# A change to a kernel

A Trainium2 kernel in Tile for eight cores. Each change is traced through the code before it is run; then its result is given, and at the end why.

## The inputs

From the reference program:

~~~python
D_MODEL = 2048
BATCH = 1
SEQ = 512
DEPTH = 1
CONV_WIDTH = D_MODEL // 2
CONV_KERNEL = 31
SSM_WIDTH = D_MODEL // 2
SSM_GROUP = 16
SSM_GROUPS = SSM_WIDTH // SSM_GROUP
SSM_STATE = 64
N_BRANCHES = 2
IN_WIDTH = 2 * CONV_WIDTH + SSM_WIDTH + N_BRANCHES * D_MODEL
PEER_HEADS = 8
PEER_KEYS = 128
PEER_EXPERTS = PEER_KEYS * PEER_KEYS
PEER_QDIM = 256
PEER_HALF = PEER_QDIM // 2
PEER_TOPK = 16
PEER_TOKEN_BLOCK = 128
RMS_EPS = 1e-6
LN_EPS = 1e-5
DT_MIN = 1e-3
DT_MAX = 1e-1
kernel_name = "hybrid_conv_s5_peer_block"
~~~

The reference program's inputs, by name, type and shape, before any split over the cores:

~~~text
x: bfloat16 [1, 512, 2048]
norm_mix: bfloat16 [1, 2048]
w_in: bfloat16 [1, 2048, 7168]
b_gate: bfloat16 [1, 4096]
conv_w_dw: bfloat16 [1, 31, 1024]
conv_b_dw: bfloat16 [1, 1024]
conv_ln_g: bfloat16 [1, 1024]
conv_ln_b: bfloat16 [1, 1024]
conv_w_out: bfloat16 [1, 1024, 2048]
ssm_a_re: bfloat16 [1, 64, 64]
ssm_a_im: bfloat16 [1, 64, 64]
ssm_log_dt: bfloat16 [1, 64]
ssm_b_re: bfloat16 [1, 64, 64, 16]
ssm_b_im: bfloat16 [1, 64, 64, 16]
ssm_c_re: bfloat16 [1, 64, 16, 64]
ssm_c_im: bfloat16 [1, 64, 16, 64]
ssm_d: bfloat16 [1, 1024]
ssm_w_val: bfloat16 [1, 1024, 2048]
ssm_w_gate: bfloat16 [1, 1024, 2048]
w_out: bfloat16 [1, 2048, 2048]
norm_ffn: bfloat16 [1, 2048]
peer_w_q: bfloat16 [1, 2048, 2048]
peer_sub_keys: bfloat16 [1, 8, 2, 128, 128]
peer_u: bfloat16 [1, 16384, 2048]
peer_v: bfloat16 [1, 16384, 2048]
norm_final: bfloat16 [2048]
~~~

## The kernel

This version passes the check below. Parts that the changes do not touch are left out, as marked.

~~~python
import math
import concourse.bass as bass
import concourse.tile as tile
from concourse import mybir
F32 = mybir.dt.float32
BF = mybir.dt.bfloat16
I32 = mybir.dt.int32
ALU = mybir.AluOpType
ACTF = mybir.ActivationFunctionType
AX = mybir.AxisListType
ALL = ("core_a", "core_b", "hbm")
GROUPS = [list(range(8))]
def input_shard_spec():
    c2 = (None, None, ALL)
    c1 = (None, ALL)
    return {
# ... lines 17 to 23 left out
        "ssm_log_dt": c1,
# ... lines 25 to 27 left out
        "ssm_c_im": (None, ALL, None, None),
        "ssm_d": c1,
        "ssm_w_val": c2,
        "ssm_w_gate": c2,
        "w_out": c2,
        "norm_ffn": c1,
        "peer_w_q": c2,
        "peer_sub_keys": (None, ALL, None, None, None),
        "peer_u": (None, ALL, None),
        "peer_v": (None, ALL, None),
    }
def kernel(tc, ins, outs):
    nc = tc.nc
    out = outs[0]
    pid = nc.partition_id()
    from contextlib import ExitStack
    st = ExitStack()
    with st:
        big = st.enter_context(tc.tile_pool(name="big", bufs=1))
        cst = st.enter_context(tc.tile_pool(name="cst", bufs=1))
        wk = st.enter_context(tc.tile_pool(name="wk", bufs=1))
        ps = st.enter_context(tc.tile_pool(name="ps", bufs=1, space=bass.MemoryType.PSUM))
# ... lines 50 to 56 stand in the diff
            return wk.tile(shape or [128, 512], dt, name="work", tag="work", bufs=6)
        def ag(o, i, pattern="R p f -> S p R f", rearr=False):
            with tc.collective(replica_groups=GROUPS, shared_outs=[o], sems=1) as cc:
                (recv,) = cc.sems
                kw = {"rearrange": pattern} if rearr else {"repeat": pattern}
                inc = cc.remote_dma_broadcast_einops(o, i, remote_sem=recv, **kw)
                cc.wait_inc(recv, inc, acquire=[o])
        V, S, T, G = nc.vector, nc.scalar, nc.tensor, nc.gpsimd
        identb = cst.tile([128, 128], BF, name="identb")
        identf = cst.tile([128, 128], F32, name="identf")
        onesf = cst.tile([128, 128], F32, name="onesf")
        G.memset(identf[:], 1.0)
        G.affine_select(out=identf[:], in_=identf[:], pattern=[[-1, 128]], compare_op=ALU.is_equal,
                        fill=0.0, base=0, channel_multiplier=1)
        V.tensor_copy(identb[:], identf[:])
# ... lines 72 to 92 stand in the diff
        vrow(49, 1, ins["conv_ln_b"][:, :])
        vrow(50, 1, ins["ssm_d"][:, :])
        bgv = ins["b_gate"][0].rearrange("(b k p) -> b k p", b=2, p=128)
        vrow(51, 2, bgv[0, bass.ds(pid * 2, 2), :])
        vrow(53, 2, bgv[1, bass.ds(pid * 2, 2), :])
# ... lines 98 to 122 stand in the diff
        xo = B("xo", [128, 4, 256], BF, 157696)
        nc.sync.dma_start(out=xo[:], in_=xv[:, :, bass.ds(pid * 256, 256)])
        w_out = B("w_out", [128, 16, 256], BF, 94208)
        nc.sync.dma_start(out=w_out[:], in_=ins["w_out"][0].rearrange("(k p) n -> p k n", p=128))
        w_q = B("w_q", [128, 16, 256], BF, 102400)
# ... lines 128 to 157 stand in the diff
        G.tensor_tensor(rs[:], rs[:], nh[:], op=ALU.pow)
# ... lines 159 to 172 stand in the diff
        gg = work()
        V.tensor_tensor(gg[:], pg[:], rrep[:], op=ALU.mult)
        S.activation(gg[:], gg[:], ACTF.Sigmoid)
        glu = cst.tile([128, 544], BF, name="glu")
        V.memset(glu[:, 0:30], 0.0)
        V.tensor_tensor(glu[:, 30:542], ga[:], gg[:], op=ALU.mult)
        pu = proj(256)
# ... lines 180 to 200 stand in the diff
        lam = cst.tile([128, 2, 4], F32, name="lam")
        for g2 in range(2):
            V.tensor_copy(lam[g2 * 64:(g2 + 1) * 64],
                          pa_t[g2 * 64:(g2 + 1) * 64].rearrange("p i (P g) -> p i P g", g=2)[:, :, :, g2])
        dt_ = cst.tile([128, 4], F32, name="dt_")
        S.activation(dt_[:], ldt[:], ACTF.Exp)
        adt = cst.tile([128, 2, 4], F32, name="adt")
        V.tensor_tensor(adt[:, 0], lam[:, 0], dt_[:], op=ALU.mult)
        V.tensor_tensor(adt[:, 1], lam[:, 1], dt_[:], op=ALU.mult)
        turn = cst.tile([128, 4], F32, name="turn")
        V.tensor_scalar(turn[:], adt[:, 1], 1.0 / (2 * math.pi), None, op0=ALU.mult)
        MAGIC = 12582912.0
        TWO_PI = 6.2831850
        iok = cst.tile([128, 64], F32, name="iok")
        G.iota(iok[:], pattern=[[1, 64]], base=0, channel_multiplier=0, allow_small_or_imprecise_dtypes=True)
        npow = 9
        def sincos(dst_c, dst_s, ang, tmp):
            for dst, sh in ((dst_s, 0.0), (dst_c, 0.25)):
                V.tensor_scalar(tmp, ang, sh, None, op0=ALU.add)
                V.tensor_scalar(dst, tmp, MAGIC, None, op0=ALU.add)
                V.tensor_scalar(dst, dst, MAGIC, None, op0=ALU.subtract)
                V.tensor_tensor(tmp, tmp, dst, op=ALU.subtract)
                S.activation(dst, tmp, ACTF.Sin, scale=TWO_PI)
        angk = cst.tile([128, 4, npow], F32, name="angk")
        V.tensor_tensor(angk[:], turn[:].unsqueeze(2).broadcast_to([128, 4, npow]),
                        iok[:, 0:npow].unsqueeze(1).broadcast_to([128, 4, npow]), op=ALU.mult)
        tmpk = cst.tile([128, 4, npow], F32, name="tmpk")
        ck = cst.tile([128, 4, npow], F32, name="ck")
        sk = cst.tile([128, 4, npow], F32, name="sk")
        sincos(ck[:], sk[:], angk[:], tmpk[:])
        mk = cst.tile([128, 4, npow], F32, name="mk")
        V.tensor_tensor(mk[:], adt[:, 0].unsqueeze(2).broadcast_to([128, 4, npow]),
                        iok[:, 0:npow].unsqueeze(1).broadcast_to([128, 4, npow]), op=ALU.mult)
        S.activation(mk[:], mk[:], ACTF.Exp)
        V.tensor_tensor(ck[:], ck[:], mk[:], op=ALU.mult)
        V.tensor_tensor(sk[:], sk[:], mk[:], op=ALU.mult)
        hs = cst.tile([128, 8, 4], F32, name="hs")
        V.tensor_scalar(hs[:, 0], turn[:], 0.5, None, op0=ALU.mult)
        V.tensor_scalar(hs[:, 1], hs[:, 0], MAGIC, None, op0=ALU.add)
        V.tensor_scalar(hs[:, 1], hs[:, 1], MAGIC, None, op0=ALU.subtract)
        V.tensor_tensor(hs[:, 0], hs[:, 0], hs[:, 1], op=ALU.subtract)
        S.activation(hs[:, 0], hs[:, 0], ACTF.Sin, scale=TWO_PI)
# ... lines 243 to 245 left out
        V.tensor_scalar(hs[:, 1], mk[:, :, 1], -1.0, None, op0=ALU.add)
        V.tensor_tensor(hs[:, 0], hs[:, 0], hs[:, 1], op=ALU.add)
        V.tensor_tensor(hs[:, 1], lam[:, 0], lam[:, 0], op=ALU.mult)
        V.tensor_tensor(hs[:, 2], lam[:, 1], lam[:, 1], op=ALU.mult)
        V.tensor_tensor(hs[:, 1], hs[:, 1], hs[:, 2], op=ALU.add)
        V.reciprocal(hs[:, 1], hs[:, 1])
        V.tensor_tensor(hs[:, 2], hs[:, 0], lam[:, 0], op=ALU.mult)
        V.tensor_tensor(hs[:, 3], sk[:, :, 1], lam[:, 1], op=ALU.mult)
        V.tensor_tensor(hs[:, 2], hs[:, 2], hs[:, 3], op=ALU.add)
        V.tensor_tensor(hs[:, 2], hs[:, 2], hs[:, 1], op=ALU.mult)
        V.tensor_tensor(hs[:, 3], sk[:, :, 1], lam[:, 0], op=ALU.mult)
        V.tensor_tensor(hs[:, 4], hs[:, 0], lam[:, 1], op=ALU.mult)
        V.tensor_tensor(hs[:, 3], hs[:, 3], hs[:, 4], op=ALU.subtract)
        V.tensor_tensor(hs[:, 3], hs[:, 3], hs[:, 1], op=ALU.mult)
        wkr = cst.tile([128, 4, 8], F32, name="wkr")
        wki = cst.tile([128, 4, 8], F32, name="wki")
        frb = hs[:, 2].unsqueeze(2).broadcast_to([128, 4, 8])
        fib = hs[:, 3].unsqueeze(2).broadcast_to([128, 4, 8])
        t8 = cst.tile([128, 4, 8], F32, name="t8")
        V.tensor_tensor(wkr[:], ck[:, :, 0:8], frb, op=ALU.mult)
        V.tensor_tensor(t8[:], sk[:, :, 0:8], fib, op=ALU.mult)
        V.tensor_tensor(wkr[:], wkr[:], t8[:], op=ALU.subtract)
        V.tensor_tensor(wki[:], ck[:, :, 0:8], fib, op=ALU.mult)
        V.tensor_tensor(t8[:], sk[:, :, 0:8], frb, op=ALU.mult)
        V.tensor_tensor(wki[:], wki[:], t8[:], op=ALU.add)
        bm = cst.tile([128, 2, 4, 32], F32, name="bm")
        G.memset(bm[:], 0.0)
        for g2 in range(2):
            V.tensor_copy(bm[g2 * 64:(g2 + 1) * 64, :, :, g2 * 16:(g2 + 1) * 16], braw[g2 * 64:(g2 + 1) * 64])
        cm = cst.tile([128, 2, 4, 32], F32, name="cm")
        G.memset(cm[:], 0.0)
        for i in range(2):
            pct = tpb([128, 128])
            T.transpose(pct[:], craw[:, i].rearrange("p d n -> p (d n)"), identb[:])
            for g2 in range(2):
                V.tensor_copy(cm[g2 * 64:(g2 + 1) * 64, i, :, g2 * 16:(g2 + 1) * 16],
# ... lines 282 to 309 stand in the diff
                tp = tpb([128, 4, 128])
# ... lines 311 to 317 stand in the diff
                         start=(comp == 0), stop=(comp == 1), tile_position=(0, 32 * P))
        KT = B("KT", [128, 8, 128], BF, 13824)
        G.memset(KT[:], 0.0)
        for P in range(4):
            V.tensor_copy(KT[32 * P:32 * P + 32, :, 32 * P:32 * P + 32], pk[32 * P:32 * P + 32])
        dsk = cst.tile([128, 128], BF, name="dsk")
        V.tensor_scalar(dsk[:], identf[:], vec[:, 50:51], None, op0=ALU.mult)
        cosT = B("cosT", [128, 4, 64], F32, 15872)
        sinT = B("sinT", [128, 4, 64], F32, 16896)
        turn8 = cst.tile([128, 4], F32, name="turn8")
        V.tensor_scalar(turn8[:], turn[:], 8.0, None, op0=ALU.mult)
        t8r = cst.tile([128, 4], F32, name="t8r")
        V.tensor_scalar(t8r[:], turn8[:], MAGIC, None, op0=ALU.add)
        V.tensor_scalar(t8r[:], t8r[:], MAGIC, None, op0=ALU.subtract)
        V.tensor_tensor(turn8[:], turn8[:], t8r[:], op=ALU.subtract)
        angc = work(shape=[128, 4, 64])
        V.tensor_tensor(angc[:], turn8[:].unsqueeze(2).broadcast_to([128, 4, 64]),
                        iok[:].unsqueeze(1).broadcast_to([128, 4, 64]), op=ALU.mult)
        tmpc = work(shape=[128, 4, 64])
        sincos(cosT[:], sinT[:], angc[:], tmpc[:])
        r8 = B("r8", [128, 2, 4, 64], F32, 17920)
        V.memset(r8[:], 1.0)
        for comp in range(2):
            V.tensor_tensor(r8[:, comp], r8[:, comp], mk[:, :, 8:9].broadcast_to([128, 4, 64]), op=ALU.mult)
        V.memset(r8[:, :, :, 0:1], 0.0)
        pm = cst.tile([128, 4], F32, name="pm")
# ... lines 344 to 353 stand in the diff
        cosb = cosT[:]
        sinb = sinT[:]
        ta = work(shape=[128, 2, 4, 64])
        tb = work(shape=[128, 2, 4, 64])
        xt = work(shape=[128, 2, 4, 64])
        for comp in range(2):
            V.tensor_tensor(ta[:, comp], px[:, comp], cosb, op=ALU.mult)
            V.tensor_tensor(tb[:, comp], px[:, comp], sinb, op=ALU.mult)
        V.tensor_tensor(xt[:, 0], ta[:, 0], tb[:, 1], op=ALU.add)
        V.tensor_tensor(xt[:, 1], ta[:, 1], tb[:, 0], op=ALU.subtract)
        wst = work(shape=[128, 2, 4, 64])
        V.tensor_tensor_scan(wst[:].rearrange("p a b c -> p (a b c)"), r8[:].rearrange("p a b c -> p (a b c)"),
                             xt[:].rearrange("p a b c -> p (a b c)"), 0.0, op0=ALU.mult, op1=ALU.add)
        ta2 = work(shape=[128, 2, 4, 64])
        tb2 = work(shape=[128, 2, 4, 64])
        for comp in range(2):
            V.tensor_tensor(ta2[:, comp], wst[:, comp], cosb, op=ALU.mult)
            V.tensor_tensor(tb2[:, comp], wst[:, comp], sinb, op=ALU.mult)
        spv = cst.tile([128, 2, 4, 68], BF, name="spv")
# ... lines 373 to 379 stand in the diff
            for j in range(8):
                for comp in range(2):
                    T.matmul(py[32 * P:32 * P + 32, j, :], XC[:, comp, j + 1, P, :], spv[:, comp, P, 0:64],
                             start=False, stop=False,
                             tile_position=(0, 32 * P), skip_group_check=True)
        T.matmul(py[:], dsk[:], ujm[:], start=False, stop=True)
        z = cst.tile([128, 512], BF, name="z")
        S.activation(z[:].rearrange("p (c j) -> p j c", j=8), py[:], ACTF.Gelu_apprx_tanh)
        zT = B("zT", [128, 8, 512], BF, 126976 + 8192)
        ag(zT[:], z[:])
        sts = cst.tile([128, 8], F32, name="sts")
        V.tensor_reduce(sts[:], sta[:].rearrange("p r f -> p f r"), axis=AX.X, op=ALU.add)
        V.tensor_scalar(sts[:], sts[:], 1.0 / 1024, None, op0=ALU.mult)
        mu = sts[:, 0:4]
        m2 = cst.tile([128, 2, 4], F32, name="m2")
        V.tensor_tensor(m2[:, 0], mu, mu, op=ALU.mult)
        V.tensor_tensor(m2[:, 0], sts[:, 4:8], m2[:, 0], op=ALU.subtract)
        V.tensor_scalar(m2[:, 0], m2[:, 0], 0.0, 1e-5, op0=ALU.max, op1=ALU.add)
        G.tensor_tensor(m2[:, 0], m2[:, 0], nh[:], op=ALU.pow)
        V.scalar_tensor_tensor(m2[:, 1], mu, -1.0, m2[:, 0], op0=ALU.mult, op1=ALU.mult)
        rl = rep_rows(m2[:, 0])
        ml = rep_rows(m2[:, 1])
        V.tensor_tensor(y[:], y[:], rl[:], op=ALU.mult)
        V.tensor_tensor(y[:], y[:], ml[:], op=ALU.add)
        ys = cst.tile([128, 512], BF, name="ys")
        S.activation(ys[:], y[:], ACTF.Silu, scale=vec[:, 48:49], bias=vec[:, 49:50])
# ... lines 406 to 416 stand in the diff
            for tt in range(4):
                T.transpose(tp[:, tt * 128:(tt + 1) * 128], xo[:, tt, j * 128:(j + 1) * 128], identb[:])
            S.copy(xr[:, j], tp[:])
        keysT = cst.tile([128, 2, 128], F32, name="keysT")
        tpk = tpb([128, 2, 128])
        for c in range(2):
            T.transpose(tpk[:, c], kraw[:, c], identb[:])
# ... lines 424 to 467 stand in the diff
        ag(st2a[:], st2[:])
        rs2 = cst.tile([128, 4], F32, name="rs2")
        V.tensor_reduce(rs2[:], st2a[:].rearrange("p r (a b) -> p b r a", a=2), axis=AX.XY, op=ALU.add)
        V.tensor_scalar(rs2[:], rs2[:], 1.0 / 2048, 1e-6, op0=ALU.mult, op1=ALU.add)
        G.tensor_tensor(rs2[:], rs2[:], nh[:], op=ALU.pow)
        rrep2 = cst.tile([128, 512], F32, name="rrep2")
# ... lines 474 to 480 stand in the diff
        pq = [acc(), acc()]
        for jj in range(2):
            for c in range(2):
                for r in range(8):
                    T.matmul(pq[c][:], w_q[:, 2 * r + jj, c * 128:(c + 1) * 128], x1gT[jj][:, r, :],
                             start=(jj == 0 and r == 0), stop=(jj == 1 and r == 7))
        qT = B("qT", [128, 2, 512], F32, 122880)
        for c in range(2):
# ... lines 489 to 512 stand in the diff
        top = cst.tile([128, 4, 2, 16], F32, name="top")
        for tt in range(4):
            for c in range(2):
                V.max(top[:, tt, c, 0:8], sS[:, tt, c])
                s2 = wk.tile([128, 128], F32, name="s2", tag="s2", bufs=2)
                V.match_replace(s2[:], top[:, tt, c, 0:8], sS[:, tt, c], -3.0e38)
                V.max(top[:, tt, c, 8:16], s2[:])
        idi = cst.tile([128, 4, 2, 16], I32, name="idi")
        V.tensor_scalar(idi[:], top[:].bitcast(I32), 127, None, op0=ALU.bitwise_and)
        idf = cst.tile([128, 4, 2, 16], BF, name="idf")
        V.tensor_copy(idf[:], idi[:])
        cand = cst.tile([128, 4, 50], F32, name="cand")
        o = 0
        for a, na, nb in segs:
            V.tensor_tensor(cand[:, :, o:o + na * nb].rearrange("p t (a b) -> p t a b", a=na),
                            top[:, :, 0, a:a + na].unsqueeze(3).broadcast_to([128, 4, na, nb]),
                            top[:, :, 1, 0:nb].unsqueeze(2).broadcast_to([128, 4, na, nb]), op=ALU.add)
            o += na * nb
        cI = cand[:].bitcast(I32)
        V.scalar_tensor_tensor(cI, cI, -256, codes[:].unsqueeze(1).broadcast_to([128, 4, 50]),
                               op0=ALU.bitwise_and, op1=ALU.bitwise_or)
        best = cst.tile([128, 4, 16], F32, name="best")
        for tt in range(4):
            V.max(best[:, tt, 0:8], cand[:, tt])
            c2 = wk.tile([128, 50], F32, name="c2", tag="c2", bufs=2)
            V.match_replace(c2[:], best[:, tt, 0:8], cand[:, tt], -3.0e38)
            V.max(best[:, tt, 8:16], c2[:])
        ab = cst.tile([128, 2, 4, 16], I32, name="ab")
        bI = best[:].bitcast(I32)
        V.tensor_scalar(ab[:, 0], bI, 4, 15, op0=ALU.logical_shift_right, op1=ALU.bitwise_and)
        V.tensor_scalar(ab[:, 1], bI, 15, None, op0=ALU.bitwise_and)
        abf = cst.tile([128, 2, 4, 16], BF, name="abf")
        V.tensor_copy(abf[:], ab[:])
        negm = cst.tile([128, 4], F32, name="negm")
        V.tensor_scalar(negm[:], best[:, :, 0], -1.0, None, op0=ALU.mult)
        ex = cst.tile([128, 4, 16], F32, name="ex")
        zz = cst.tile([128, 4], F32, name="zz")
        for tt in range(4):
            S.activation(ex[:, tt], best[:, tt], ACTF.Exp, bias=negm[:, tt:tt + 1], accum_out=zz[:, tt:tt + 1])
        V.reciprocal(zz[:], zz[:])
        pl = cst.tile([128, 4, 3, 16], BF, name="pl")
        V.tensor_tensor(pl[:, :, 2], ex[:], zz[:].unsqueeze(2).broadcast_to([128, 4, 16]), op=ALU.mult)
        for c in range(2):
            eq = wk.tile([128, 64, 16], BF, name="eq", tag="eq", bufs=1)
            V.tensor_tensor(eq[:], abf[:, c].rearrange("p t k -> p (t k)").unsqueeze(2).broadcast_to([128, 64, 16]),
                            io16[:].unsqueeze(1).broadcast_to([128, 64, 16]), op=ALU.is_equal)
            eqv = eq[:].rearrange("p (t k) a -> p t k a", t=4)
            V.tensor_tensor(eqv, eqv, idf[:, :, c].unsqueeze(2).broadcast_to([128, 4, 16, 16]), op=ALU.mult)
            red = wk.tile([128, 4, 16], F32, name="red", tag="red", bufs=1)
            V.tensor_reduce(red[:], eqv, axis=AX.X, op=ALU.add)
# ... lines 563 to 568 stand in the diff
            raw = B(f"uraw{l}", [128, 2048], BF, 65536 + (l % 4) * 4096)
            nc.sync.dma_start(out=raw[:], in_=uv[l])
            ut = B(f"ut{l}", [128, 16, 128], BF, l * 4096)
            for q in range(2):
# ... lines 573 to 613 stand in the diff
            for jj in range(2):
                for r in range(8):
                    T.matmul(p[:], UT[l][:, 2 * r + jj, :], x1gT[jj][:, r, :],
                             start=(jj == 0 and r == 0), stop=(jj == 1 and r == 7))
            t = work()
            V.tensor_tensor(t[:], p[:], rrep2[:], op=ALU.mult)
            S.activation(W[:, l], t[:], ACTF.Gelu_apprx_tanh)
        for l in range(16):
            wl = W[:, l].rearrange("p (r j) -> p r j", r=8)
            V.tensor_tensor(wl, wl, Gr[:, :, l, :], op=ALU.mult)
# ... lines 624 to 634 stand in the diff
            snd = B(f"snd{tt}", [128, 2048], BF, 98304 + tt * 4096)
            for dc in range(4):
                p = acc()
                for l in range(16):
# ... lines 639 to 657 stand in the diff
~~~

## The check

Each version is built for the chip and then run in the instruction-level simulator with its race detector on. The run must end, and the outputs must be finite and agree with the reference within bounds. A version can fail by a data race, a semaphore race, a deadlock, NaN or inf, wrong values, a read of memory that it has not written, or a refusal by the build. The simulator fills memory that was never written with NaN and refuses most reads of bytes that still belong to an earlier tile. Tile gives a tile its slot at its first write; tiles of one tag take their slots in the order in which the code first writes them, while other ready work may be reordered; a deadlock over slots is found when the kernel is built.

## Change 1, to the kernel above

~~~diff
--- before.py
+++ after.py
@@ -50,7 +50,9 @@
         def B(name, shape, dt, off):
             return big.tile(shape, dt, name=name, offset=off)
         def acc(dt=F32, shape=None):
-            return ps.tile(shape or [128, 512], dt, name="acc", tag="acc", bufs=6)
+            return ps.tile(shape or [128, 512], dt, name="acc", tag="acc", bufs=4)
+        def sd(dt=F32, shape=None):
+            return ps.tile(shape or [128, 512], dt, name="sd", tag="sd", bufs=2)
         def tpb(shape, dt=BF):
             return ps.tile(shape, dt, name="tpb", tag="tpb", bufs=2)
         def work(dt=F32, shape=None):
@@ -72,21 +74,36 @@
         V.memset(onesf[:], 1.0)
         nh = cst.tile([128, 4], F32, name="nh")
         V.memset(nh[:], -0.5)
+        selT = B("selT", [128, 896], BF, 155648)
+        G.memset(selT[:], 1.0)
+        G.affine_select(out=selT[:], in_=selT[:], pattern=[[-1, 896]], compare_op=ALU.is_equal,
+                        fill=0.0, base=384, channel_multiplier=1)
+        sel = cst.tile([128, 4, 64], BF, name="sel")
+        for tt in range(4):
+            G.tensor_copy(sel[:, tt], selT[:, bass.ds(pid * 64 + (384 - 128 * tt), 64)])
         x_sb = B("x_sb", [128, 4, 2048], BF, 110592)
         xv = ins["x"][0].rearrange("(t p) d -> p t d", p=128)
-        for dc in range(4):
-            nc.sync.dma_start(out=x_sb[:, :, dc * 512:(dc + 1) * 512], in_=xv[:, :, dc * 512:(dc + 1) * 512])
-        vr = cst.tile([64, 128], BF, name="vr")
-        G.memset(vr[:], 0.0)
-        def vrow(r, n, src):
-            nc.sync.dma_start(out=vr[r:r + n, :], in_=src)
-        vrow(0, 16, ins["norm_mix"][0].rearrange("(k p) -> k p", p=128))
         w_in = B("w_in", [128, 16, 896], BF, 36864)
         wv = ins["w_in"][0].rearrange("(k p) n -> p k n", p=128)
-        for o, n, b0 in ((0, 128, 0), (128, 128, 1024), (256, 128, 2048)):
+        def load_x(dc):
+            nc.sync.dma_start(out=x_sb[:, :, dc * 512:(dc + 1) * 512], in_=xv[:, :, dc * 512:(dc + 1) * 512])
+        def load_w(o, n, b0, hh):
+            nc.sync.dma_start(out=w_in[:, hh * 8:hh * 8 + 8, o:o + n],
+                              in_=wv[:, hh * 8:hh * 8 + 8, bass.ds(pid * n + b0, n)])
+        vr1 = cst.tile([16, 128], BF, name="vr1")
+        nc.scalar.dma_start(out=vr1[:], in_=ins["norm_mix"][0].rearrange("(k p) -> k p", p=128))
+        load_x(0)
+        load_x(1)
+        load_w(0, 128, 0, 0)
+        load_x(2)
+        load_w(0, 128, 0, 1)
+        load_x(3)
+        for o, b0 in ((128, 1024), (256, 2048)):
             for hh in range(2):
-                nc.sync.dma_start(out=w_in[:, hh * 8:hh * 8 + 8, o:o + n],
-                                  in_=wv[:, hh * 8:hh * 8 + 8, bass.ds(pid * 128 + b0, n)])
+                load_w(o, 128, b0, hh)
+        vr = cst.tile([41, 128], BF, name="vr")
+        def vrow(r, n, src):
+            nc.scalar.dma_start(out=vr[r - 16:r - 16 + n, :], in_=src)
         vrow(16, 31, ins["conv_w_dw"][0])
         vrow(47, 1, ins["conv_b_dw"][:, :])
         vrow(48, 1, ins["conv_ln_g"][:, :])
@@ -98,25 +115,25 @@
         vrow(55, 2, ins["norm_ffn"][0].rearrange("(k p) -> k p", p=128))
         a_raw = cst.tile([8, 2, 2, 64], BF, name="a_raw")
         for i, nm in enumerate(("ssm_a_re", "ssm_a_im")):
-            for dup in range(2):
-                nc.sync.dma_start(out=a_raw[:, i, dup, :], in_=ins[nm][0])
+            nc.scalar.dma_start(out=a_raw[:, i, 0, :], in_=ins[nm][0])
         ldt = cst.tile([128, 4], BF, name="ldt")
         for g2 in range(2):
-            nc.sync.dma_start(out=ldt[g2 * 64:(g2 + 1) * 64, :],
-                              in_=ins["ssm_log_dt"][0].rearrange("(P g) -> g P", g=2)[g2:g2 + 1, :].broadcast_to([64, 4]))
+            nc.scalar.dma_start(out=ldt[g2 * 64:(g2 + 1) * 64, :],
+                                in_=ins["ssm_log_dt"][0].rearrange("(P g) -> g P", g=2)[g2:g2 + 1, :].broadcast_to([64, 4]))
         braw = cst.tile([128, 2, 4, 16], BF, name="braw")
         for i, nm in enumerate(("ssm_b_re", "ssm_b_im")):
             bv = ins[nm][0].rearrange("(P g) n h -> g n P h", g=2)
             for g2 in range(2):
-                nc.sync.dma_start(out=braw[g2 * 64:(g2 + 1) * 64, i], in_=bv[g2])
+                nc.scalar.dma_start(out=braw[g2 * 64:(g2 + 1) * 64, i], in_=bv[g2])
         craw = cst.tile([128, 2, 2, 64], BF, name="craw")
         for i, nm in enumerate(("ssm_c_re", "ssm_c_im")):
-            for dup in range(2):
-                nc.sync.dma_start(out=craw[:, i, dup, :], in_=ins[nm][0].rearrange("g h n -> (g h) n"))
+            nc.scalar.dma_start(out=craw[:, i, 0, :], in_=ins[nm][0].rearrange("g h n -> (g h) n"))
+        for i in range(2):
+            G.tensor_copy(a_raw[:, i, 1, :], a_raw[:, i, 0, :])
+            G.tensor_copy(craw[:, i, 1, :], craw[:, i, 0, :])
         for o, b0 in ((384, 3072), (640, 5120)):
             for hh in range(2):
-                nc.sync.dma_start(out=w_in[:, hh * 8:hh * 8 + 8, o:o + 256],
-                                  in_=wv[:, hh * 8:hh * 8 + 8, bass.ds(pid * 256 + b0, 256)])
+                load_w(o, 256, b0, hh)
         wb3 = B("wb3", [128, 3, 8, 256], BF, 81920)
         for i, nm in enumerate(("conv_w_out", "ssm_w_val", "ssm_w_gate")):
             nc.sync.dma_start(out=wb3[:, i], in_=ins[nm][0].rearrange("(k p) n -> p k n", p=128))
@@ -128,30 +145,39 @@
         nc.sync.dma_start(out=w_q[:], in_=ins["peer_w_q"][0].rearrange("(k p) n -> p k n", p=128))
         kraw = cst.tile([128, 2, 128], BF, name="kraw")
         nc.sync.dma_start(out=kraw[:], in_=ins["peer_sub_keys"][0, 0].rearrange("c n d -> n c d"))
-        tpv = tpb([128, 64])
-        T.transpose(tpv[:], vr[:], identb[0:64, 0:64])
         vec = cst.tile([128, 64], F32, name="vec")
-        V.tensor_copy(vec[:], tpv[:])
+        tpv = tpb([128, 16])
+        T.transpose(tpv[:], vr1[:], identb[0:16, 0:16])
+        V.tensor_copy(vec[:, 0:16], tpv[:])
         def rep_rows(v4, dst=None):
             dg = work()
             for tt in range(4):
                 V.tensor_scalar(dg[:, tt * 128:(tt + 1) * 128], identf[:], v4[:, tt:tt + 1], None, op0=ALU.mult)
-            p = acc()
+            p = sd()
             T.matmul(p[:], onesf[:], dg[:], start=True, stop=True)
             r = dst if dst is not None else work()
             V.tensor_copy(r[:], p[:])
             return r
         xgT = B("xgT", [128, 16, 512], BF, 20480)
         ss = cst.tile([128, 4, 4], F32, name="ss")
+        pa = acc()
         for dc in range(4):
             for k in range(dc * 4, dc * 4 + 4):
                 tp = tpb([128, 512])
                 for tt in range(4):
                     T.transpose(tp[:, tt * 128:(tt + 1) * 128], x_sb[:, tt, k * 128:(k + 1) * 128], identb[:])
-                V.tensor_scalar(xgT[:, k, :], tp[:], vec[:, k:k + 1], None, op0=ALU.mult)
+                if k % 3 == 2:
+                    S.activation(xgT[:, k, :], tp[:], ACTF.Copy, scale=vec[:, k:k + 1])
+                else:
+                    V.tensor_scalar(xgT[:, k, :], tp[:], vec[:, k:k + 1], None, op0=ALU.mult)
+            for k in range(dc * 4, dc * 4 + 4):
+                T.matmul(pa[:], w_in[:, k, 0:128], xgT[:, k, :], start=(k == 0), stop=(k == 15))
             for tt in range(4):
                 junk = wk.tile([128, 512], BF, name="junk", tag="junk", bufs=1)
                 S.activation(junk[:], x_sb[:, tt, dc * 512:(dc + 1) * 512], ACTF.Square, accum_out=ss[:, tt, dc:dc + 1])
+        tpv2 = tpb([128, 41])
+        T.transpose(tpv2[:], vr[:], identb[0:41, 0:41])
+        V.tensor_copy(vec[:, 16:57], tpv2[:])
         rs = cst.tile([128, 4], F32, name="rs")
         V.tensor_reduce(rs[:], ss[:], axis=AX.X, op=ALU.add)
         V.tensor_scalar(rs[:], rs[:], 1.0 / 2048, 1e-6, op0=ALU.mult, op1=ALU.add)
@@ -159,14 +185,15 @@
         rrep = cst.tile([128, 512], F32, name="rrep")
         rep_rows(rs, rrep)
         diag = B("diag", [128, 31, 128], BF, 143360)
-        for k in range(31):
-            G.tensor_scalar(diag[:, k, :], identf[:], vec[:, 16 + k:17 + k], None, op0=ALU.mult)
+        for k0 in range(0, 31, 8):
+            n = min(8, 31 - k0)
+            V.tensor_tensor(diag[:, k0:k0 + n, :], identb[:].unsqueeze(1).broadcast_to([128, n, 128]),
+                            vec[:, 16 + k0:16 + k0 + n].unsqueeze(2).broadcast_to([128, n, 128]), op=ALU.mult)
         def proj(o):
             p = acc()
             for k in range(16):
                 T.matmul(p[:], w_in[:, k, o:o + 128], xgT[:, k, :], start=(k == 0), stop=(k == 15))
             return p
-        pa = proj(0)
         pg = proj(128)
         ga = work()
         V.tensor_tensor(ga[:], pa[:], rrep[:], op=ALU.mult)
@@ -180,21 +207,6 @@
         ujm = cst.tile([128, 8, 64], BF, name="ujm")
         V.tensor_tensor(ujm[:].rearrange("p j c -> p c j"), pu[:].rearrange("p (c j) -> p c j", j=8),
                         rrep[:].rearrange("p (c j) -> p c j", j=8), op=ALU.mult)
-        pc = acc()
-        for k in range(31):
-            T.matmul(pc[:], diag[:, k, :], glu[:, k:k + 512], start=(k == 0), stop=(k == 30))
-        y = B("y", [128, 512], F32, 149504)
-        S.activation(y[:], pc[:], ACTF.Identity, bias=vec[:, 47:48])
-        ysq = work()
-        S.activation(ysq[:], y[:], ACTF.Square)
-        pst = acc(shape=[128, 2, 4])
-        for i, src in enumerate((y, ysq)):
-            for tt in range(4):
-                T.matmul(pst[:, i, tt:tt + 1], src[:, tt * 128:(tt + 1) * 128], onesf[:, 0:1], start=True, stop=True)
-        stl = cst.tile([128, 8], F32, name="stl")
-        V.tensor_copy(stl[:], pst[:].rearrange("p a b -> p (a b)"))
-        sta = cst.tile([128, 8, 8], F32, name="sta")
-        ag(sta[:], stl[:])
         pa_t = tpb([128, 2, 8])
         for i in range(2):
             T.transpose(pa_t[:, i, :], a_raw[:, i].rearrange("g d n -> g (d n)"), identb[0:8, 0:8])
@@ -282,28 +294,24 @@
                               pct[g2 * 64:(g2 + 1) * 64].rearrange("p (P g h) -> p P g h", g=2, h=16)[:, :, g2, :])
         XB = B("XB", [128, 2, 8, 4, 32], BF, 0)
         XC = B("XC", [128, 2, npow, 4, 32], BF, 4096)
-        tA = B("tA", [128, 4, 32], F32, 8704)
-        tB = B("tB", [128, 4, 32], F32, 8704 + 512)
-        def cplx(dr, di, ar, ai, br, bi, neg_im):
-            G.tensor_tensor(tA[:], ar, br, op=ALU.mult)
-            G.tensor_tensor(tB[:], ai, bi, op=ALU.mult)
-            G.tensor_tensor(dr, tA[:], tB[:], op=ALU.subtract)
-            tC = wk.tile([128, 4, 32], F32, name="tC", tag="tC", bufs=2)
-            tD = wk.tile([128, 4, 32], F32, name="tD", tag="tD", bufs=2)
-            V.tensor_tensor(tC[:], ar, bi, op=ALU.mult)
-            V.tensor_tensor(tD[:], ai, br, op=ALU.mult)
+        tq = [B(f"tq{i}", [128, 8, 4, 32], F32, 65536 + i * 4096) for i in range(4)]
+        def cplx(dr, di, ar, ai, b, neg_im):
+            ar, ai = (v.rearrange("p P k -> p k P").unsqueeze(3).broadcast_to([128, 8, 4, 32]) for v in (ar, ai))
+            br, bi = (b[:, i].unsqueeze(1).broadcast_to([128, 8, 4, 32]) for i in range(2))
+            tA, tB, tC, tD = (t[:] for t in tq)
+            G.tensor_tensor(tA, ar, br, op=ALU.mult)
+            G.tensor_tensor(tB, ai, bi, op=ALU.mult)
+            G.tensor_tensor(dr, tA, tB, op=ALU.subtract)
+            V.tensor_tensor(tC, ar, bi, op=ALU.mult)
+            V.tensor_tensor(tD, ai, br, op=ALU.mult)
             if neg_im:
-                V.scalar_tensor_tensor(di, tC[:], -1.0, tD[:], op0=ALU.mult, op1=ALU.subtract)
+                V.scalar_tensor_tensor(di, tC, -1.0, tD, op0=ALU.mult, op1=ALU.subtract)
             else:
-                V.tensor_tensor(di, tC[:], tD[:], op=ALU.add)
-        for k in range(8):
-            cplx(XB[:, 0, k], XB[:, 1, k],
-                 wkr[:, :, k:k + 1].broadcast_to([128, 4, 32]), wki[:, :, k:k + 1].broadcast_to([128, 4, 32]),
-                 bm[:, 0], bm[:, 1], False)
-        for k in range(npow):
-            cplx(XC[:, 0, k], XC[:, 1, k],
-                 ck[:, :, k:k + 1].broadcast_to([128, 4, 32]), sk[:, :, k:k + 1].broadcast_to([128, 4, 32]),
-                 cm[:, 0], cm[:, 1], True)
+                V.tensor_tensor(di, tC, tD, op=ALU.add)
+        cplx(XB[:, 0], XB[:, 1], wkr[:], wki[:], bm, False)
+        V.tensor_copy(XC[:, 0, 0], cm[:, 0])
+        V.tensor_scalar(XC[:, 1, 0], cm[:, 1], -1.0, None, op0=ALU.mult)
+        cplx(XC[:, 0, 1:9], XC[:, 1, 1:9], ck[:, :, 1:9], sk[:, :, 1:9], cm, True)
         XBT = B("XBT", [128, 2, 8, 128], BF, 9728)
         for comp in range(2):
             for kh in range(2):
@@ -311,7 +319,7 @@
                 for k4 in range(4):
                     T.transpose(tp[:, k4], XB[:, comp, kh * 4 + k4].rearrange("p a b -> p (a b)"), identb[:])
                 S.copy(XBT[:, comp, kh * 4:kh * 4 + 4, :], tp[:])
-        pk = acc(shape=[128, 8, 32])
+        pk = sd(shape=[128, 8, 32])
         for P in range(4):
             for comp in range(2):
                 T.matmul(pk[32 * P:32 * P + 32], XB[:, comp, 0, P, :], XC[:, comp, 0:8, P, :],
@@ -344,10 +352,37 @@
         G.memset(pm[:], 0.0)
         for P in range(4):
             G.memset(pm[32 * P:32 * P + 32, P:P + 1], 1.0)
+        pc = acc()
+        for k in range(31):
+            T.matmul(pc[:], diag[:, k, :], glu[:, k:k + 512], start=(k == 0), stop=(k == 30))
+        y = B("y", [128, 512], F32, 149504)
+        S.activation(y[:], pc[:], ACTF.Identity, bias=vec[:, 47:48])
+        ysq = work()
+        S.activation(ysq[:], y[:], ACTF.Square)
+        pst = sd(shape=[128, 2, 4])
+        for i, src in enumerate((y, ysq)):
+            for tt in range(4):
+                T.matmul(pst[:, i, tt:tt + 1], src[:, tt * 128:(tt + 1) * 128], onesf[:, 0:1], start=True, stop=True)
+        stl = cst.tile([128, 8], F32, name="stl")
+        V.tensor_copy(stl[:], pst[:].rearrange("p a b -> p (a b)"))
+        sta = cst.tile([128, 8, 8], F32, name="sta")
+        ag(sta[:], stl[:])
+        ioi = cst.tile([128, 128], I32, name="ioi")
+        G.iota(ioi[:], pattern=[[1, 128]], base=0, channel_multiplier=0)
+        codes = cst.tile([128, 50], I32, name="codes")
+        segs = [(0, 1, 16), (1, 1, 8), (2, 1, 5), (3, 1, 4), (4, 1, 3), (5, 3, 2), (8, 8, 1)]
+        o = 0
+        for a, na, nb in segs:
+            G.iota(codes[:, o:o + na * nb], pattern=[[16, na], [1, nb]], base=16 * a, channel_multiplier=0)
+            o += na * nb
+        io16 = cst.tile([128, 16], BF, name="io16")
+        V.tensor_copy(io16[:], ioi[:, 0:16])
+        ohio = cst.tile([128, 128, 8], BF, name="ohio")
+        G.tensor_copy(ohio[:], ioi[:].unsqueeze(2).broadcast_to([128, 128, 8]))
         uP = B("uP", [128, 4, 8, 64], BF, 151552)
         for P in range(4):
             V.tensor_scalar(uP[:, P], ujm[:], pm[:, P:P + 1], None, op0=ALU.mult)
-        px = acc(shape=[128, 2, 4, 64])
+        px = sd(shape=[128, 2, 4, 64])
         for comp in range(2):
             for j in range(8):
                 T.matmul(px[:, comp], XBT[:, comp, 7 - j, :], uP[:, :, j, :], start=(j == 0), stop=(j == 7))
@@ -373,7 +408,7 @@
         V.memset(spv[:, :, :, 0:1], 0.0)
         V.tensor_tensor(spv[:, 0, :, 1:65], ta2[:, 0], tb2[:, 1], op=ALU.subtract)
         V.tensor_tensor(spv[:, 1, :, 1:65], ta2[:, 1], tb2[:, 0], op=ALU.add)
-        py = acc(shape=[128, 8, 64])
+        py = sd(shape=[128, 8, 64])
         for k in range(8):
             T.matmul(py[:, k:8, :], KT[:, k, :], ujm[:, 0:8 - k, :], start=(k == 0), stop=False)
         for P in range(4):
@@ -406,11 +441,13 @@
         ysT = B("ysT", [128, 8, 512], BF, 126976)
         ag(ysT[:], ys[:])
         sg = B("sg", [128, 4, 512], BF, 143360)
-        for i in range(4):
+        def gate(i):
             p = proj(384 + i * 128)
             t = work()
             V.tensor_tensor(t[:], p[:], rrep[:], op=ALU.mult)
             S.activation(sg[:, i], t[:], ACTF.Sigmoid, bias=vec[:, 51 + i:52 + i])
+        for i in range(4):
+            gate(i)
         xr = B("xr", [128, 2, 512], BF, 147456)
         for j in range(2):
             tp = tpb([128, 512])
@@ -424,44 +461,46 @@
         S.copy(keysT[:], tpk[:])
         mTs = []
         for j in range(2):
-            pv, pgt, pb = acc(), acc(), acc()
+            pb, pgt, pv = acc(), acc(), acc()
             for k in range(8):
-                T.matmul(pv[:], wb3[:, 1, k, j * 128:(j + 1) * 128], zT[:, k, :], start=(k == 0), stop=(k == 7))
+                T.matmul(pb[:], wb3[:, 0, k, j * 128:(j + 1) * 128], ysT[:, k, :], start=(k == 0), stop=(k == 7))
             for k in range(8):
                 T.matmul(pgt[:], wb3[:, 2, k, j * 128:(j + 1) * 128], zT[:, k, :], start=(k == 0), stop=(k == 7))
             for k in range(8):
-                T.matmul(pb[:], wb3[:, 0, k, j * 128:(j + 1) * 128], ysT[:, k, :], start=(k == 0), stop=(k == 7))
+                T.matmul(pv[:], wb3[:, 1, k, j * 128:(j + 1) * 128], zT[:, k, :], start=(k == 0), stop=(k == 7))
+            t0 = work()
+            V.tensor_tensor(t0[:], pb[:], sg[:, j], op=ALU.mult)
             sgt = work()
             S.activation(sgt[:], pgt[:], ACTF.Sigmoid)
             V.tensor_tensor(sgt[:], sgt[:], sg[:, 2 + j], op=ALU.mult)
             V.tensor_tensor(sgt[:], pv[:], sgt[:], op=ALU.mult)
-            t0 = work()
-            V.tensor_tensor(t0[:], pb[:], sg[:, j], op=ALU.mult)
             m = wk.tile([128, 512], BF, name="m", tag="m", bufs=2)
             V.tensor_tensor(m[:], t0[:], sgt[:], op=ALU.add)
             mT = B(f"mT{j}", [128, 8, 512], BF, 110592 + j * 8192)
             ag(mT[:], m[:])
             mTs.append(mT)
         px1 = [acc(), acc()]
+        for j in range(2):
+            T.matmul(px1[j][:], identb[:], xr[:, j], start=True, stop=False)
         for jj in range(2):
             for j in range(2):
                 for r in range(8):
                     T.matmul(px1[j][:], w_out[:, 2 * r + jj, j * 128:(j + 1) * 128], mTs[jj][:, r, :],
-                             start=(jj == 0 and r == 0), stop=(jj == 1 and r == 7))
+                             start=False, stop=(jj == 1 and r == 7))
         x1T = B("x1T", [128, 2, 512], F32, 151552)
         x1gT = []
-        pst2 = acc(shape=[128, 2, 4])
+        pst2 = sd(shape=[128, 2, 4])
         for j in range(2):
-            V.tensor_tensor(x1T[:, j], px1[j][:], xr[:, j], op=ALU.add)
             x1g = wk.tile([128, 512], BF, name="x1g", tag="m", bufs=2)
-            S.activation(x1g[:], x1T[:, j], ACTF.Copy, scale=vec[:, 55 + j:56 + j])
+            V.tensor_scalar(x1g[:], px1[j][:], vec[:, 55 + j:56 + j], None, op0=ALU.mult)
             t = B(f"x1gT{j}", [128, 8, 512], BF, 126976 + j * 8192)
             ag(t[:], x1g[:])
             x1gT.append(t)
             sq = work()
-            S.activation(sq[:], x1T[:, j], ACTF.Square)
+            S.activation(sq[:], px1[j][:], ACTF.Square)
             for tt in range(4):
                 T.matmul(pst2[:, j, tt:tt + 1], sq[:, tt * 128:(tt + 1) * 128], onesf[:, 0:1], start=True, stop=True)
+            S.copy(x1T[:, j], px1[j][:])
         st2 = cst.tile([128, 8], F32, name="st2")
         V.tensor_copy(st2[:], pst2[:].rearrange("p a b -> p (a b)"))
         st2a = cst.tile([128, 8, 8], F32, name="st2a")
@@ -474,7 +513,7 @@
         rep_rows(rs2, rrep2)
         x1tok = cst.tile([128, 4, 256], F32, name="x1tok")
         for tt in range(4):
-            tp = tpb([128, 256], F32)
+            tp = sd(shape=[128, 256])
             for j in range(2):
                 T.transpose(tp[:, j * 128:(j + 1) * 128], x1T[:, j, tt * 128:(tt + 1) * 128], identf[:])
             S.copy(x1tok[:, tt], tp[:])
@@ -489,24 +528,12 @@
             S.copy(qT[:, c], pq[c][:])
         sS = B("sS", [128, 4, 2, 128], F32, 143360)
         for th in range(2):
-            p = acc(shape=[128, 2, 2, 128])
+            p = sd(shape=[128, 2, 2, 128])
             for t2 in range(2):
                 tt = th * 2 + t2
                 for c in range(2):
                     T.matmul(p[:, t2, c], qT[:, c, tt * 128:(tt + 1) * 128], keysT[:, c, :], start=True, stop=True)
                 V.tensor_scalar(sS[:, tt], p[:, t2], rs2[:, tt:tt + 1], None, op0=ALU.mult)
-        ioi = cst.tile([128, 128], I32, name="ioi")
-        G.iota(ioi[:], pattern=[[1, 128]], base=0, channel_multiplier=0)
-        codes = cst.tile([128, 50], I32, name="codes")
-        segs = [(0, 1, 16), (1, 1, 8), (2, 1, 5), (3, 1, 4), (4, 1, 3), (5, 3, 2), (8, 8, 1)]
-        o = 0
-        for a, na, nb in segs:
-            G.iota(codes[:, o:o + na * nb], pattern=[[16, na], [1, nb]], base=16 * a, channel_multiplier=0)
-            o += na * nb
-        io16 = cst.tile([128, 16], BF, name="io16")
-        V.tensor_copy(io16[:], ioi[:, 0:16])
-        io128 = cst.tile([128, 128], BF, name="io128")
-        V.tensor_copy(io128[:], ioi[:])
         sI = sS[:].bitcast(I32).rearrange("p a c n -> p (a c) n")
         V.scalar_tensor_tensor(sI, sI, -128, ioi[:].unsqueeze(1).broadcast_to([128, 8, 128]),
                                op0=ALU.bitwise_and, op1=ALU.bitwise_or)
@@ -563,6 +590,31 @@
             V.tensor_copy(pl[:, :, c], red[:])
         rec = B("rec", [128, 8, 192], BF, 147456)
         ag(rec[:], pl[:].rearrange("p a b c -> p (a b c)"))
+        psel = sd(shape=[128, 3, 64])
+        recT = B("recT", [128, 12, 8, 16], BF, 150528)
+        V.tensor_copy(recT[:], rec[:].rearrange("p h (t k) -> p t h k", k=16))
+        for q in range(3):
+            for tt in range(4):
+                T.matmul(psel[:, q], recT[:, tt * 3 + q].rearrange("p h k -> p (h k)"), sel[:, tt], start=(tt == 0), stop=(tt == 3))
+        idxT = cst.tile([128, 3, 64], BF, name="idxT")
+        V.tensor_copy(idxT[:], psel[:])
+        Gs = B("Gs", [128, 8, 16, 64], BF, 98304)
+        for jc in range(8):
+            oa = B(f"oa{jc}", [128, 128, 8], BF, 114688 + (jc % 2) * 2048)
+            ob = B(f"ob{jc}", [128, 128, 8], BF, 114688 + 4096 + (jc % 2) * 2048)
+            ia, ib, wt = (idxT[:, i, jc * 8:jc * 8 + 8].unsqueeze(1).broadcast_to([128, 128, 8]) for i in range(3))
+            V.tensor_tensor(ob[:], ohio[:], ib, op=ALU.is_equal)
+            V.tensor_tensor(oa[:], ohio[:], ia, op=ALU.is_equal)
+            V.tensor_tensor(oa[:], oa[:], wt, op=ALU.mult)
+            for h in range(2):
+                p = sd(shape=[128, 4, 128])
+                for j in range(4):
+                    T.matmul(p[:, j], ob[:, :, h * 4 + j], oa[:, :, h * 4 + j], start=True, stop=True)
+                j0 = jc * 8 + h * 4
+                S.copy(Gs[:].rearrange("p s l j -> p j (s l)")[:, j0:j0 + 4, :], p[:])
+        Gr = B("Gr", [128, 8, 16, 64], BF, 143360)
+        ag(Gr[:].rearrange("p s l j -> p s (l j)"), Gs[:].rearrange("p s l j -> p s (l j)"),
+           "R p S f -> S p R f", rearr=True)
         UT = []
         uv = ins["peer_u"][0].rearrange("(l p) d -> l p d", p=128)
         for l in range(16):
@@ -573,41 +625,8 @@
                 tp = tpb([128, 8, 128])
                 for k in range(8):
                     T.transpose(tp[:, k], raw[:, (q * 8 + k) * 128:(q * 8 + k + 1) * 128], identb[:])
-                (V.tensor_copy if q == 0 else S.copy)(ut[:, q * 8:q * 8 + 8, :], tp[:])
+                (V.tensor_copy if (2 * l + q) % 3 == 0 else S.copy)(ut[:, q * 8:q * 8 + 8, :], tp[:])
             UT.append(ut)
-        selT = B("selT", [128, 896], BF, 155648)
-        G.memset(selT[:], 1.0)
-        G.affine_select(out=selT[:], in_=selT[:], pattern=[[-1, 896]], compare_op=ALU.is_equal,
-                        fill=0.0, base=384, channel_multiplier=1)
-        sel = cst.tile([128, 4, 64], BF, name="sel")
-        for tt in range(4):
-            G.tensor_copy(sel[:, tt], selT[:, bass.ds(pid * 64 + (384 - 128 * tt), 64)])
-        psel = acc(shape=[128, 3, 64])
-        recT = B("recT", [128, 12, 8, 16], BF, 150528)
-        V.tensor_copy(recT[:], rec[:].rearrange("p h (t k) -> p t h k", k=16))
-        for q in range(3):
-            for tt in range(4):
-                T.matmul(psel[:, q], recT[:, tt * 3 + q].rearrange("p h k -> p (h k)"), sel[:, tt], start=(tt == 0), stop=(tt == 3))
-        idxT = cst.tile([128, 3, 64], F32, name="idxT")
-        V.tensor_copy(idxT[:], psel[:])
-        Gs = B("Gs", [128, 8, 16, 64], BF, 98304)
-        for jc in range(8):
-            oa = B(f"oa{jc}", [128, 8, 128], BF, 114688 + (jc % 2) * 2048)
-            ob = B(f"ob{jc}", [128, 8, 128], BF, 114688 + 4096 + (jc % 2) * 2048)
-            for j in range(8):
-                t = jc * 8 + j
-                V.tensor_scalar(oa[:, j], io128[:], idxT[:, 0, t:t + 1], idxT[:, 2, t:t + 1],
-                                op0=ALU.is_equal, op1=ALU.mult)
-                V.tensor_scalar(ob[:, j], io128[:], idxT[:, 1, t:t + 1], None, op0=ALU.is_equal)
-            for h in range(2):
-                p = acc(shape=[128, 4, 128])
-                for j in range(4):
-                    T.matmul(p[:, j], ob[:, h * 4 + j], oa[:, h * 4 + j], start=True, stop=True)
-                j0 = jc * 8 + h * 4
-                S.copy(Gs[:].rearrange("p s l j -> p j (s l)")[:, j0:j0 + 4, :], p[:])
-        Gr = B("Gr", [128, 8, 16, 64], BF, 143360)
-        ag(Gr[:].rearrange("p s l j -> p s (l j)"), Gs[:].rearrange("p s l j -> p s (l j)"),
-           "R p S f -> S p R f", rearr=True)
         W = B("W", [128, 16, 512], BF, 81920)
         for l in range(16):
             p = acc()
@@ -624,11 +643,11 @@
         vv = ins["peer_v"][0].rearrange("(l p) d -> l p d", p=128)
         VT = []
         for l in range(16):
-            vt = B(f"vt{l}", [128, 2048], BF, l * 4096)
+            vt = B(f"vt{l}", [128, 2048], BF, l * 4096 if l < 12 else 65536 + (l - 12) * 4096)
             nc.sync.dma_start(out=vt[:], in_=vv[l])
             VT.append(vt)
-        gf = B("gf", [128, 2048], BF, 114688)
-        nc.sync.dma_start(out=gf[:], in_=ins["norm_final"][:].unsqueeze(0).broadcast_to([128, 2048]))
+        gfo = cst.tile([128, 256], BF, name="gfo")
+        nc.sync.dma_start(out=gfo[:], in_=ins["norm_final"][bass.ds(pid * 256, 256)].unsqueeze(0).broadcast_to([128, 256]))
         ov = out[0].rearrange("(t p) d -> t p d", p=128)
         fs = cst.tile([128, 4], F32, name="fs")
         for tt in range(4):
@@ -639,19 +658,27 @@
                     T.matmul(p[:], W[:, l, tt * 128:(tt + 1) * 128], VT[l][:, dc * 512:(dc + 1) * 512],
                              start=(l == 0), stop=(l == 15))
                 S.copy(snd[:, dc * 512:(dc + 1) * 512], p[:])
-            rcv = B(f"rcv{tt}", [128, 8, 256], BF, 65536 + tt * 4096)
+            rcv = B(f"rcv{tt}", [128, 8, 256], BF, 49152 + tt * 4096)
             ag(rcv[:], snd[:].rearrange("p (s f) -> p s f", s=8), "R p S f -> S p R f", rearr=True)
             sm = wk.tile([128, 256], F32, name="sm", tag="sm", bufs=1)
-            V.tensor_reduce(sm[:], rcv[:].rearrange("p r f -> p f r"), axis=AX.X, op=ALU.add)
-            x2 = wk.tile([128, 256], BF, name="x2", tag="x2", bufs=2)
-            V.tensor_tensor(x2[:], sm[:], x1tok[:, tt], op=ALU.add)
-            fin = B(f"fin{tt}", [128, 8, 256], BF, 126976 + tt * 4096)
+            if tt < 3:
+                V.tensor_reduce(sm[:], rcv[:].rearrange("p r f -> p f r"), axis=AX.X, op=ALU.add)
+                V.tensor_tensor(sm[:], sm[:], x1tok[:, tt], op=ALU.add)
+            else:
+                p = sd(shape=[128, 256])
+                for r in range(8):
+                    T.matmul(p[:], identb[:], rcv[:, r, :], start=(r == 0), stop=(r == 7))
+                V.tensor_tensor(sm[:], p[:], x1tok[:, tt], op=ALU.add)
+            x2 = wk.tile([128, 258], BF, name="x2", tag="x2", bufs=2)
+            V.tensor_tensor(x2[:, 0:256], sm[:], gfo[:], op=ALU.mult)
+            jk = work(shape=[128, 256])
+            S.activation(jk[:], sm[:], ACTF.Square, accum_out=x2[:, 256:258].bitcast(F32))
+            fin = B(f"fin{tt}", [128, 8, 258], BF, 126976 + tt * 4128)
             ag(fin[:], x2[:])
-            fl = fin[:].rearrange("p r f -> p (r f)")
-            ot = B(f"ot{tt}", [128, 2048], BF, 143360 + tt * 4096)
-            S.activation(ot[:], fl, ACTF.Square, accum_out=fs[:, tt:tt + 1])
             rf = wk.tile([128, 1], F32, name="rf", tag="rf", bufs=2)
-            V.tensor_scalar(rf[:], fs[:, tt:tt + 1], 1.0 / 2048, 1e-6, op0=ALU.mult, op1=ALU.add)
+            V.tensor_reduce(rf[:], fin[:, :, 256:258].bitcast(F32).rearrange("p r o -> p (r o)"), axis=AX.X, op=ALU.add)
+            V.tensor_scalar(rf[:], rf[:], 1.0 / 2048, 1e-6, op0=ALU.mult, op1=ALU.add)
             G.tensor_tensor(rf[:], rf[:], nh[:, 0:1], op=ALU.pow)
-            V.scalar_tensor_tensor(ot[:], fl, rf[:], gf[:], op0=ALU.mult, op1=ALU.mult)
-            nc.sync.dma_start(out=ov[tt], in_=ot[:])
+            ot = B(f"ot{tt}", [128, 8, 256], BF, 143488 + tt * 4096)
+            V.tensor_scalar(ot[:], fin[:, :, 0:256], rf[:], None, op0=ALU.mult)
+            nc.sync.dma_start(out=ov[tt], in_=ot[:].rearrange("p r f -> p (r f)"))
~~~

### Trace

**Step 1. The diff, hunk by hunk.**
- PSUM tags: `acc` drops from 6 to 4, a new `sd` has 2, and `tpb` keeps 2.
- Loads: `selT`/`sel` move to the start; `vr` splits into `vr1` (16 rows) and `vr` (41 rows); small loads move to the scalar queue; G copies fill the duplicates in `a_raw` and `craw`.
- Front: `pa` accumulates inside the transpose loop; `diag` is built by V from broadcasts.
- State-space part: `cplx` is batched through `tq` at 65536; the conv block moves after `pm`; index constants move earlier, with a new `ohio`.
- Middle: branch order changes; `xr` enters `px1` through an identity matmul.
- Experts: selection moves ahead of `UT`; `oa`/`ob` become `[128, 128, 8]`; `idxT` becomes BF.
- Tail: `vt`, `rcv`, `fin` and `ot` move; `x2` carries a sum of squares; `gfo` replaces `gf`; the `tt == 3` sum uses PE.

**Step 2. PSUM slots.** Banks are 4 + 2 + 2 = 8, the full partition. `acc` first writes run pa, pg, pu, pc, four gates, then pb, pgt, pv twice. The fifth branch tile, pgt of j = 1, needs pb of j = 0, which is freed by `V.tensor_tensor(t0[:], pb[:], sg[:, j]...)`. That read needs no later PE work. `sd` runs rrep, pk, pst, px, py, rl, ml, pst2, rrep2, four tp, two score tiles, psel, sixteen expert tiles and one last. Each is evacuated by an instruction that does not depend on a later `sd` tile, for example `V.tensor_copy(stl[:], ...)` for pst. No slot cycle appears.

**Step 3. Small vectors.** Is every `vr` row written? Minus 16: 0–30, 31, 32, 33, 34, 35–36, 37–38, 39–40. All 41 are. `vec[:, 16:57]` covers the highest use, `vec[:, 55 + j:56 + j]`. The transpose into `[128, 41]` has an odd count. The Trainium skill's PSUM page says the last 2-byte slot is paired with zero, so column 41 becomes zero; the tile pads to a bank and the copy reads 41 columns. `vec[:, 0:16]` is written before the xgT scaling reads it.

**Step 4. Input loads.** `bass.ds(pid * n + b0, n)` gives pid·128 + 0, 1024, 2048, and pid·256 + 3072, 5120 for n = 256, the old ranges. For `pa`, k = 0..7 uses half 0, k = 15 half 1; both are loaded under `w_in`. The group starts at k == 0 and stops at 15 in its own bank, while transposes go to `tpb` banks, so their clears do not touch it.

**Step 5. `diag`.** k0 = 0, 8, 16, 24 gives n = 8, 8, 8, 7; vec columns 16..46. `y` at 149504–151552 overlaps `diag` (143360–151296), but y comes from the finished `pc`, whose matmuls are the last readers of `diag`. `sg` at 143360 follows too.

**Step 6. `cplx`.** Each `tq` is 8·4·32·4 = 4096 bytes, spanning 65536–81920, between `w_in` and `wb3`. `ar` becomes [128, 8, 4, 32] by k, P and a broadcast; `b[:, i].unsqueeze(1)` matches. Is skipping k = 0 right for XC? There ck = 1 and sk = 0, so real = cm0 and imaginary = −cm1, which the two V lines write. Slices 1:9 fill the other eight of npow = 9. G operands are SBUF only. `uraw` later takes these bytes; Tile orders that against the last reader.

**Step 7. Work slots.** angc, tmpc, ysq, ta, tb, xt fill six; wst, ta2, tb2 reuse the first three. ysq's last readers are the `pst` matmuls, which stand ahead of px on PE and need nothing from tb2. This closes.

**Step 8. `px1`.** `start=True, stop=False` with identb and `xr` gives xr exactly in fp32; later matmuls use `start=False`, one bank per j. V, then S twice, read px1[j]; Tile serializes two engines on a bank. `x1T` is written by `S.copy` before the x1tok transposes.

**Step 9. Experts.** `idxT` in BF holds integers to 127 exactly, and weights that were BF in `pl`. `ohio[p, v, j] = v`; for jc = 0 and jc = 7, `idxT[:, i, jc*8:jc*8+8]` covers tokens 0–7 and 56–63. `ob[:, :, h*4+j]` is [128, 128] at step 8, within the step range the TensorE page gives for weight loading. `Gs` 98304–114688 covers w_out's end, w_q and part of mT0, all consumed. `oa`/`ob` reach 122880. `Gr` covers rec, recT, sS and x1T, all read before. `sel` was copied out of `selT`, so Gr may cover 155648.

**Step 10. Tail addresses.** vt 0–11 end at 49152, vt 12–15 take 65536–81920, rcv 49152–65536, W 81920–98304, snd to 114688. fin is 4128 bytes each and ends at 126976 + 16512 = 143488, where ot starts. fin3 shares 128 bytes with Gr, whose readers finished before the W matmuls. These regions do not collide among live tiles.

**Step 11. Space, in bytes.** big now ends at 143488 + 16384 = 159872. With 32-byte padding, `wk` sums to 21312 (work 12288, junk 1024, m 2048, s2 1024, c2 448, eq 2048, red 256, sm 1024, x2 1088, rf 64). `cst` sums to about 31296, including ohio 2048, gfo 512, vr1 256 and idxT 384. Total 212480 against about 212,800 (about 208 KiB). The older version makes about 212160 the same way. It fits with about 300 left; dropping tC/tD pays for ohio.

**Step 12. The packed sum.** `x2[:, 256:258].bitcast(F32)` is one fp32 at byte 512, aligned. In fin it sits at r·516 + 512, a multiple of 4. V and S write all 258 columns before `ag`. Could halves of an fp32 look like a bf16 NaN? About one low half in 256 would, but the transfer copies bytes and every compute reader uses the F32 view. Whether the simulator inspects copied values as BF is not shown. `"p r o -> p (r o)"` has r step 129 and o of size 1; a strict merge rule could object, and nothing printed settles that.

**Step 13. Tail arithmetic.** rf sums eight partial sums, divides by 2048, adds eps and takes power −0.5; ot = (x·g)·rf matches the old formula. The tt = 3 identity matmuls sum eight rcv slices in fp32 in one group. `fs` is left without a writer or a reader.

**Step 14. Scalar queue.** `bass.ds(pid * 2, 2)` now resolves on the scalar queue; sync and gpsimd already use pid. The Trainium skill allows plain DMA from ACT. The G duplicates read rows the DMAs wrote, a tracked dependency.

**Step 15. Weighing.** No certain fault was found. The riskiest new access is the fp32 sum carried in BF tiles; it is closed by alignment and by `accum_out=x2[:, 256:258].bitcast(F32)` preceding the `ag`. Remaining doubt lies in a build refusal over that view or the narrow space margin, then in a NaN check on copied halves. The forecast is a pass.

Verdict before the run: it passes the check (chance of passing: 75 in 100).

### Result

The version produced NaN or inf.

~~~text
concourse.bass_interp.WorkerFailure: Worker process crashed during simulation: 7 (exit code 1)
Worker 7 raised bass_rust.NonfiniteError: x2_2216 has 1 nan elements, 0.0030281007751937986%
~~~

## Trying a fix

Step 12 raised this fault and left it open. In `x2_2216`, 0.0030281% is one element of 128·258 = 33024, counted as BF; halves of the fp32 sum are the likely source. `accum_out=x2[:, 256:258].bitcast(F32)` set it off, so both columns need real BF numbers.

~~~diff
--- before.py
+++ after.py
@@ -673,9 +673,11 @@
             V.tensor_tensor(x2[:, 0:256], sm[:], gfo[:], op=ALU.mult)
             jk = work(shape=[128, 256])
-            S.activation(jk[:], sm[:], ACTF.Square, accum_out=x2[:, 256:258].bitcast(F32))
+            S.activation(jk[:], sm[:], ACTF.Square, accum_out=fs[:, tt:tt + 1])
+            V.tensor_copy(x2[:, 256:257], fs[:, tt:tt + 1])
+            V.tensor_tensor(x2[:, 257:258], fs[:, tt:tt + 1], x2[:, 256:257], op=ALU.subtract)
             fin = B(f"fin{tt}", [128, 8, 258], BF, 126976 + tt * 4128)
             ag(fin[:], x2[:])
             rf = wk.tile([128, 1], F32, name="rf", tag="rf", bufs=2)
-            V.tensor_reduce(rf[:], fin[:, :, 256:258].bitcast(F32).rearrange("p r o -> p (r o)"), axis=AX.X, op=ALU.add)
+            V.tensor_reduce(rf[:], fin[:, :, 256:258].unsqueeze(1), axis=AX.XY, op=ALU.add)
             V.tensor_scalar(rf[:], rf[:], 1.0 / 2048, 1e-6, op0=ALU.mult, op1=ALU.add)
             G.tensor_tensor(rf[:], rf[:], nh[:, 0:1], op=ALU.pow)
~~~

Column 256 holds the rounded sum and column 257 its remainder, both finite BF numbers, so the gather meets no stray bit pattern. The reduction adds 16 values in fp32, with a relative error near 2^-18 from the split. `fs` is already declared, and its 32 bytes are already in the `cst` sum. The `XY` form follows `rs2`. What remains is a fault later in the tail that the NaN hid, such as an address overlap. Chance of passing: 85 in 100.

The patched version passed the check.

The run confirms that finite BF numbers in columns 256 and 257 clear the message, and that the `XY` reduction and the space hold; it does not show which instruction raised it, and the patched version was not run on a chip. The patch removes the halves to which the check objected and keeps the sum in the gather; it only quiets the check, since a byte copy read back through the fp32 view loses nothing. It gives up the exact fp32 sum, since the remainder is rounded, and adds two V instructions before `ag`. "need real BF numbers" is too strong: fp32 tiles with BF views for the data are another place to mend, not run.

## Why change 1 failed

The case turns on what the message shows: the checker counted all 33024 elements of `x2` as BF, although two columns had been written through an fp32 view. BF is the tile's declared type and also the type of the view `x2[:]` that `ag` reads; the message does not tell which of the two decides. A low half is NaN in that type when eight bits are all ones and the seven below are not all zero: 254 of 65536 patterns. Before the change `x2` held only BF results, and the squares were summed after the gather, into the fp32 tile `fs`.

On a chip only the checker objects (not run): the copy keeps its dtype and so moves bytes, and the sole reader of those columns takes them back through `.bitcast(F32)`.

The trace in hindsight. Step 12 found the place and even the rate ("one low half in 256"; exactly 254 in 65536), then stopped at "Whether the simulator inspects copied values as BF is not shown". It did not multiply the rate by the number of halves. With 128 per tile, 512 per core and 4096 in all, about 16 NaNs are expected if the bits are evenly spread, so the whole verdict hung on that one open question. The check lists "NaN or inf" apart from "wrong values", and the tile's declaration is `x2 = wk.tile([128, 258], BF, ...)`; together they left a test of the bytes as BF open.

Step 15 then called the access "closed by alignment", which answers another question: alignment makes the fp32 write legal and says nothing about how its halves read as BF. It also ranked a build refusal ahead of the NaN. The build refused neither the view `"p r o -> p (r o)"` nor the space, since the simulation started; those two doubts were unfounded.

To carry over. When a change stores fp32 bits through a bitcast in a bf16 tile under this simulator, count the low halves and multiply by about 1/258: the bytes may be judged as BF even though every compute reader uses the fp32 view.
